# A change to a kernel

A Trainium2 kernel in Tile. Each change is traced through the code before it is run; then its result is given, and at the end why.

## The inputs

From the reference program:

~~~python
D_MODEL = 1024
BATCH = 1
SEQ = 512
DEPTH = 1
GRID_W = 64
NA_HEADS = 16
NA_HEAD_DIM = 64
ATTN_W = NA_HEADS * NA_HEAD_DIM
WIN_R = 8
WIN_C = 16
SSD_EXPAND = 2
D_INNER = SSD_EXPAND * D_MODEL
SSD_HEAD_DIM = 64
SSD_HEADS = D_INNER // SSD_HEAD_DIM
SSD_GROUPS = 8
HEADS_PER_GROUP = SSD_HEADS // SSD_GROUPS
D_STATE = 128
CONV_K = 5
CHUNK = 128
CONV_CH = D_INNER + 2 * SSD_GROUPS * D_STATE
NORM_GROUP = D_INNER // SSD_GROUPS
D_FF = 4 * D_MODEL
N_BRANCH = 2
N_IN = 3 * ATTN_W + D_INNER + CONV_CH + 2 * SSD_HEADS + N_BRANCH * D_MODEL
DN_ALPHA = (2 * DEPTH) ** 0.25
DN_BETA = (8 * DEPTH) ** -0.25
LN_EPS = 1e-5
RMS_EPS = 1e-5
kernel_name = "hybrid_natten_ssd_deepnorm_encoder"
~~~

The reference program's inputs, by name, type and shape:

~~~text
x: float32 [1, 512, 1024]
ln0_g: float32 [1024]
ln0_b: float32 [1024]
w_in: float32 [1, 1024, 11328]
conv_w: float32 [1, 5, 4096]
conv_b: float32 [1, 4096]
a_log: float32 [1, 2, 32]
dt_bias: float32 [1, 2, 32]
d_skip: float32 [1, 32]
ssd_norm_w: float32 [1, 2048]
rpb: float32 [1, 16, 15, 31]
w_attn_br: float32 [1, 1024, 1024]
w_ssd_br: float32 [1, 2048, 1024]
b_gate: float32 [1, 2048]
w_o: float32 [1, 1024, 1024]
ln1_g: float32 [1, 1024]
ln1_b: float32 [1, 1024]
w_ff1: float32 [1, 1024, 4096]
w_ff2: float32 [1, 4096, 1024]
ln2_g: float32 [1, 1024]
ln2_b: float32 [1, 1024]
~~~

## The kernel

This version passes the check below. Parts that the changes do not touch are left out, as marked.

~~~python
import heapq
import random
from contextlib import ExitStack
import numpy as np
import concourse.bass as bass
import concourse.tile as tile
from concourse import mybir
from concourse._compat import with_exitstack
F32 = mybir.dt.float32
F32R = mybir.dt.float32r
I32 = mybir.dt.int32
AF = mybir.ActivationFunctionType
# ... lines 13 to 16 left out
S = 512
D = 1024
NT = S // P
# ... lines 20 to 34 left out
BANKS = {"mm": 2, "tr": 2, "cb": 1, "yd": 1, "so": 2}
# ... lines 36 to 52 left out
LN0_BANKS = (("tr", "tr", "yd", "so"), ("tr", "tr", "yd", "tr"))
# ... lines 54 to 90 left out
class Plan:
# ... lines 92 to 94 left out
        self.tags, self.ops, self.tiles = tags, [], {}
# ... lines 96 to 113 left out
    def order(self, nudges=()):
# ... lines 115 to 134 left out
            o["tiles"] = sorted({k[0] for k in o["r"] + o["w"] if k[0] in self.tiles})
            for t in o["tiles"]:
# ... lines 137 to 139 left out
        first = {t: u[0] for t, u in users.items()}
        fixed = {}
        for t, u in users.items():
            tag = self.tiles[t].tag
            if tag in ("mm", "ws", "wh", "wl"):
                fixed.setdefault(tag, []).append(t)
        for tag, ts in fixed.items():
            ts.sort(key=lambda t: first[t])
            for a, b in zip(ts, ts[self.tags[tag]:]):
                pred[first[b]].update(users[a])
# ... lines 150 to 173 left out
        held = set()
# ... lines 175 to 184 left out
        waiting = [i for i in range(n) if not deg[i]]
# ... lines 186 to 192 left out
        while done < n:
# ... lines 194 to 203 left out
                for x in ops[i]["tiles"]:
# ... lines 205 to 218 left out
                    for x in o["tiles"]:
# ... lines 220 to 231 left out
                for x in o["tiles"]:
# ... lines 233 to 253 left out
            assert events or done >= n, "the plan is stuck"
# ... lines 255 to 260 left out
        at = {i: p for p, i in enumerate(order)}
        pred = [set(p) for p in self.pred]
        slots = {g: [None] * c for g, c in self.tags.items()}
        for i in order:
            for x in ops[i]["tiles"]:
# ... lines 266 to 280 left out
        for _ in range(n):
# ... lines 282 to 321 left out
def encoder_layer(ctx, tc, x, w_in, w_attn_br, w_ssd_br, w_o, w_ff1, w_ff2, pcols, rows64,
# ... lines 323 to 325 left out
        if dbg is not None and name in dbg:
            nc.sync.dma_start(dbg[name], ap)
    cp = ctx.enter_context(tc.tile_pool(name="cp", bufs=1))
    wp = ctx.enter_context(tc.tile_pool(name="wp", bufs=2))
    dp = ctx.enter_context(tc.tile_pool(name="dp", bufs=1, space=DRAM))
    psx = ctx.enter_context(tc.tile_pool(name="psx", bufs=1, space=PSUM))
    def split_weights(parts, nk, ncol, name, hi, lo, eng=nc.vector, pool=None, after=None):
        st = (pool or wp).tile([P, nk, ncol], F32, tag="ws", name=f"ws_{name}")
# ... lines 334 to 351 left out
            hi, lo = [pool.tile([P, nk, ncol], F32R, tag=n, name=f"{n}_{name}") for n in ("wh", "wl")]
# ... lines 353 to 386 left out
    ge = tc.tile_pool(name="ge", bufs=1, side="right", reuse_waits="tile")
# ... lines 388 to 400 left out
    def to_channels(xn, t0, nt, gcol, bcol, dsth, dstl, keep, name):
        for k in range(KD):
            tp = psx.tile([P, nt, P], F32, tag="tr", bufs=BANKS["tr"], name=f"tp_{name}_{k}")
# ... lines 404 to 412 left out
    def project(ps, w, col, width=P):
        wh, wl = w
        for k in range(KD):
            ins = mm3(ps, wh[:, k, col : col + width], wl[:, k, col : col + width], hTh[:, k, :],
                      hTl[:, k, :], k == 0, k == KD - 1)
        return ins
    def by_dir(t, c, g):
        return t[:, c, :].rearrange("p (d h) -> p d h", d=2)[:, :, g * HPG : (g + 1) * HPG]
    plan = Plan({"mm": BANKS["mm"], "tr": BANKS["tr"], "cb": BANKS["cb"], "yd": BANKS["yd"],
                 "so": BANKS["so"], "ws": 2, "wh": 2, "wl": 2, "cv": 6, "sz": 1, "btok": 1, "xtok": 1,
# ... lines 423 to 425 left out
    def bank(name, tag, shape):
        return plan.tile(name, tag, psx, shape, F32)
    def local(name, tag, shape, dtype=F32):
        return plan.tile(name, tag, sbp, shape, dtype)
    def slab(name, parts, nk, ncol, engs, shift=0):
        ws = plan.tile(f"ws_{name}", "ws", wp, [P, nk, ncol], F32)
        wh, wl = [plan.tile(f"{n}_{name}", n, wp, [P, 2112], F32R, lambda t: wide(t, nk, shift))
                  for n in ("wh", "wl")]
        c = 0
        keys = []
        for j, (src, r0, c0, n) in enumerate(parts):
            op("SP", 4.0 * n / ncol, lambda src=src, r0=r0, c0=c0, n=n, c=c: nc.sync.dma_start(
                ws()[:, :, c : c + n],
                src[r0 : r0 + nk * P, c0 : c0 + n].rearrange("(k p) c -> p k c", p=P)),
               r=[("behind", 0)], w=[(ws.name, j)], at=4.8 if name == "x0" else 4.4)
# ... lines 441 to 452 left out
    def load(key, us, dst, source, at=0.0):
        op("SP", us, lambda: nc.sync.dma_start(dst() if callable(dst) else dst, source),
           r=() if key[0] in (xts[0].name, xts[1].name) else [("behind", 0)], w=[key], at=at)
    xts = [plan.tile(f"xt{t}", "bc", sbp, [P, D], F32) for t in range(NT)]
    xns = [plan.tile(f"xn{t}", "gt", gep, [P, D], F32) for t in range(NT)]
# ... lines 458 to 462 left out
    op("POOL", 0.2, lambda: nc.gpsimd.tensor_copy(xts[2]()[:1, :1], xts[0]()[:1, :1]),
       r=[(xts[0].name, 0)], w=[(xts[2].name, 0), ("behind", 0)])
# ... lines 465 to 521 left out
    dtps = bank("ps_dt", "cb", [P, S])
# ... lines 523 to 525 left out
    for half in range(2):
        sl = slice(half * 256, (half + 1) * 256)
        tps = [bank(f"tp_h0_{half}_{i}", b, [P, 2, 2, P]) for i, b in enumerate(LN0_BANKS[half])]
# ... lines 529 to 565 left out
    op("SP", 1.1, load_cst, r=[("behind", 0)], w=[("cst", 0)], at=5.0)
# ... lines 567 to 581 left out
    tpd = bank("tp_dt", "tr", [P, NT, 64])
# ... lines 583 to 642 left out
    pcs = bank("pcs", "cb", [P, 2, NT, 64])
# ... lines 644 to 648 left out
    for d, (tri, tag) in enumerate(((tri_f, "yd"), (tri_b, "yd"))):
        pt = bank(f"ps_acsT{d}", tag, [P, S])
# ... lines 651 to 670 left out
        wh, wl = w
# ... lines 672 to 679 left out
    def conv(g, i, ps, ct):
        acc = local(f"cv{g}_{i}", "cv", [P, S])
        def tap(j):
            return pc[:, PC_CW + ct * 5 + j : PC_CW + ct * 5 + j + 1]
        op("ACT", 0.78, lambda: nc.scalar.activation(acc(), ps(), AF.Identity,
                                                     bias=pc[:, PC_CB + ct : PC_CB + ct + 1],
                                                     scale=tap(2)), r=[(ps.name, 0), (ps.name, 1)],
           w=[(acc.name, 0)])
        for j in (0, 1, 3, 4):
# ... lines 689 to 691 left out
            op("DVE", 0.75, lambda j=j, o=o, n=n: nc.vector.scalar_tensor_tensor(
                out=acc()[:, o], in0=ps()[:, n], scalar=tap(j), in1=acc()[:, o], op0=ALU.mult,
                op1=ALU.add), r=[(ps.name, 0), (ps.name, 1), (acc.name, 0)], w=[(acc.name, 0)])
        op("ACT", 0.64, lambda: nc.scalar.activation(acc(), acc(), AF.Silu), r=[(acc.name, 0)],
           w=[(acc.name, 0)], table="silu")
        return acc
    def ssd_project(g, wb, wx):
        parts = ((wb, 0, 16 + g), (wb, P, 24 + g), (wx, 0, 2 * g), (wx, P, 2 * g + 1))
        if g:
            out = []
            for i, (w, col, ct) in enumerate(parts):
                ps = bank(f"ps_x{g}_{i}", "mm", [P, S])
# ... lines 704 to 706 left out
        pss = [bank(f"ps_x0_{i}", tag, [P, S]) for i, tag in enumerate(("mm", "mm", "so", "so"))]
# ... lines 708 to 719 left out
    def z_project(g):
        wh, wl = slab(f"z{g}", [(w_in, 0, OFF_Z + g * 256, 256)], KD, 256, (nc.gpsimd, nc.gpsimd), 16)
        sz = local(f"sz{g}", "sz", [P, NT, 256])
        for c2 in range(2):
            ps = bank(f"ps_z{g}_{c2}", "mm", [P, 2, 256])
# ... lines 725 to 746 left out
    def ssd(g, bT, cT, x0, x1):
        xT = (x0, x1)
        hs = slice(g * HPG, (g + 1) * HPG)
        tpb = bank(f"tp_b{g}", "tr", [P, NT, P])
# ... lines 751 to 757 left out
        cb = bank(f"cb{g}", "cb", [P, NT, P])
        def f_cb():
            for c in range(NT):
                sl = slice(c * P, (c + 1) * P)
                nc.tensor.matmul(cb()[:, c, :], bT()[:, sl], cT()[:, sl], start=True, stop=True)
        op("PE", 0.9, f_cb, r=[(bT.name, 0), (cT.name, 0), ("amd", 0)], w=[(cb.name, 0)])
        xtok = local(f"xtok{g}", "xtok", [P, NT, 256])
        for c2 in range(2):
            tpx = bank(f"tp_x{g}_{c2}", "tr", [P, 2, 256])
# ... lines 767 to 778 left out
        for c in range(NT):
            op("DVE", 0.37, lambda c=c: nc.vector.tensor_tensor_reduce(
                out=junk(), in0=cb()[:, c, :], in1=ident, scale=1.0, scalar=0.0, op0=ALU.mult,
                op1=ALU.add, accum_out=cbd()[:, c : c + 1]), r=[(cb.name, 0)],
# ... lines 783 to 810 left out
        st = bank(f"st{g}_03", "so", [P, 2, 256])
# ... lines 812 to 819 left out
        for step, (src, dst, si, di) in enumerate((((2, 3), (4, -1), (2, 5), (4, 3)),
                                                   ((4, -1), (6, -5), (4, 3), (6, 1)))):
            st_ = bank(f"st{g}_{step}", "so", [P, 2, 256])
# ... lines 823 to 835 left out
        for c2 in range(2):
            cs = slice(2 * c2, 2 * c2 + 2)
            yd = bank(f"yd{g}_{c2}", "yd", [P, 2, 256])
            for c in (2 * c2, 2 * c2 + 1):
# ... lines 840 to 852 left out
                op("DVE", 0.69, lambda c=c, bc=bc: nc.vector.tensor_tensor(
                    out=bc()[:, 1], in0=bc()[:, 1], in1=cb()[:, c : c + 1, :].to_broadcast([P, HPG, P]),
                    op=ALU.mult), r=[(bc.name, 1), (cb.name, 0)], w=[(bc.name, 1)])
# ... lines 856 to 865 left out
            for c in (2 * c2, 2 * c2 + 1):
                ds = [d for d in range(2) if (c, d) not in ((0, 0), (3, 1))]
                yo = bank(f"yo{g}_{c}", "so", [P, 2, 256])
# ... lines 869 to 892 left out
    def gated_norm(g, yz, sz):
# ... lines 894 to 919 left out
        for _ in range(3):
# ... lines 921 to 938 left out
        for i in range(2):
            tpy = bank(f"tp_y{g}_{i}", "tr", [P, NT, P])
# ... lines 941 to 952 left out
    def ssd_branch(g, yh, yl):
        wh, wl = slab(f"sbr{g}", [(w_ssd_br, g * 256, 0, D)], 2, D, SBR_ENG)
        for d in range(KD):
            ps = bank(f"ps_sbr{g}_{d}", "mm", [P, S])
# ... lines 957 to 969 left out
    def behind(ins, other, why):
        tc.add_manual_dep(ins.ins, other.ins.name, mybir.DependencyInfo(
            mybir.DependencyClass.Sync, mybir.DependencyReason.DATA), reason=why)
    def merge_gates(d2, br, tags=None, after=None):
        wg = weights([(w_in, 0, OFF_G + br * D + d2 * 256, 256)], KD, 256, f"g{d2}_{br}")
        gt = gep.tile([P, 2, S], F32, tag="gt", bufs=4, name=f"gt{d2}_{br}")
        sig = []
        for j in range(2):
            d = 2 * d2 + j
            tag = tags[j] if tags else "mm"
# ... lines 980 to 983 left out
        if tags:
            for x in sig if after else sig[:1]:
                behind(x, after or done, "one change of the table")
        return gt
    def gate_ops(d2, br):
        wg = slab(f"g{d2}_{br}", [(w_in, 0, OFF_G + br * D + d2 * 256, 256)], KD, 256,
                  (nc.vector, nc.vector))
        gt = plan.tile(f"gt{d2}_{br}", "gt", gep, [P, 2, S], F32)
        for j in range(2):
            d = 2 * d2 + j
            ps = bank(f"ps_g{d}_{br}", "mm", [P, S])
# ... lines 995 to 1040 left out
    for s in range(2):
        pss = [psx.tile([P, 512], F32, tag=tag, bufs=BANKS[tag], name=f"ps_v{s}_{b}")
               for b, tag in enumerate(("so", "tr", "so", "tr"))]
# ... lines 1044 to 1057 left out
    at = tc.tile_pool(name="at", bufs=1, reuse_waits="tile")
# ... lines 1059 to 1069 left out
    for pr in range(NH // 2):
        wqk = weights([(w_in, 0, OFF_Q + pr * P, P), (w_in, 0, OFF_K + pr * P, P)], KD, 256, f"qk{pr}")
        psq = psx.tile([P, S], F32, tag="mm", bufs=BANKS["mm"], name=f"ps_q{pr}")
# ... lines 1073 to 1083 left out
        psk = psx.tile([P, S], F32, tag="mm", bufs=BANKS["mm"], name=f"ps_k{pr}")
# ... lines 1085 to 1093 left out
        for hh in range(2):
# ... lines 1095 to 1116 left out
            for m2 in range(2):
                pss = psx.tile([P, 2, 256], F32, tag="so", bufs=BANKS["so"], name=f"pss{h}_{m2}")
# ... lines 1119 to 1139 left out
            for b2 in range(2):
                tp = psx.tile([P, 2, 2, P], F32, tag="tr", bufs=BANKS["tr"], name=f"tp_p{h}_{b2}")
# ... lines 1142 to 1172 left out
        elif pr > 3:
            for k in (2 * (pr - 4), 2 * (pr - 4) + 1):
                ins = high(k)
    gates.append([merge_gates(1, 0, ("cb", "mm")), merge_gates(1, 1, ("mm", "cb"), last)])
# ... lines 1177 to 1180 left out
    for k in range(KD):
        low = nc.vector.tensor_tensor(out=aTl[k], in0=aT[:, k], in1=aTh[:, k].bitcast(F32),
                                      op=ALU.subtract)
        if 2 <= k < 6:
            behind(low, spread, "the last head's weights")
    ya = app.tile([P, KD, S], F32, tag="aT", name="ya")
    for d2 in range(4):
        wa = weights([(w_attn_br, 0, d2 * 256, 256)], KD, 256, f"abr{d2}",
                     nc.vector if d2 else nc.gpsimd,
                     after=(high_t.ins, high_t.ins) if d2 == 1 else None)
        tag = ("so", "mm")[d2 % 2]
        pss = [psx.tile([P, S], F32, tag=tag, bufs=BANKS[tag], name=f"ps_abr{2 * d2 + j}")
               for j in range(2)]
        def steps(j, ks, parts):
            ins = []
            for k in ks:
                w = [t[:, k, j * P : (j + 1) * P] for t in wa]
                for p, (u, v) in enumerate(((w[0], aTh[:, k, :]), (w[1], aTh[:, k, :]), (w[0], aTl[k]))):
                    if p in parts:
                        ins.append(nc.tensor.matmul(pss[j], u, v, start=k + p == 0,
                                                    stop=k == KD - 1 and p == 2))
            return ins
# ... lines 1203 to 1205 left out
        else:
            for j in range(2):
                steps(j, range(6), (0, 1))
            for j in range(2):
                behind(steps(j, range(6), (2,))[0], last, "the last head")
# ... lines 1211 to 1232 left out
    for d2 in range(4):
# ... lines 1234 to 1236 left out
        for j in range(2):
# ... lines 1238 to 1240 left out
            if d2 == 0:
                behind(gy, vdone, "the values")
# ... lines 1243 to 1254 left out
        r = gep.tile([P, D], F32, tag="gt", bufs=4, name=f"row{i}")
        nc.sync.dma_start(r, ln_rows[i].partition_broadcast(P))
        return r
    row1 = [row(2), row(3)]
# ... lines 1259 to 1261 left out
    fp = ctx.enter_context(tc.tile_pool(name="fp", bufs=1, reuse_waits="tile"))
    h1Th = fp.tile([P, KD, S], F32R, tag="h1Th", name="h1Th")
    h1Tl = fp.tile([P, KD, S], F32R, tag="h1Tl", name="h1Tl")
    acc = [fp.tile([P, D], F32, name=f"acc{t}") for t in range(NT)]
    h0.update({t: first_norm(t, acc[t], nc.gpsimd) for t in (2, 3)})
    w3p = ctx.enter_context(tc.tile_pool(name="w3", bufs=1, reuse_waits="tile"))
# ... lines 1268 to 1280 left out
        return [pool.tile(shape, F32R, tag=n, name=f"{n}_{name}") for n in ("wh3", "wl3")]
# ... lines 1282 to 1292 left out
    for t2 in range(2):
        toks = (2 * t2, 2 * t2 + 1)
        for c in range(2):
            cs = slice(c * 512, (c + 1) * 512)
            tag = ("mm", "so")[c]
# ... lines 1298 to 1305 left out
        if t2:
            early = []
            for s in range(2):
                w1 = weights([(w_ff1, 0, s * 256, 256)], KD, 256, f"f1_0_{s}", shift=16)
                for j in range(2):
                    tag = ("so", "yd", "cb", "so")[2 * s + j]
# ... lines 1312 to 1314 left out
        for t in toks:
            layer_norm_core(epp, h0[t], acc[t], f"1_{t}")
        if not t2:
            h1a = [gep.tile([P, 4, 256], F32, tag="gt", bufs=4, name=f"h1a{i}") for i in range(2)]
        keep = [h1b[:, k] if t2 else h1a[k // 4][:, k % 4] for k in range(KD)]
        to_channels([acc[t] for t in toks], toks[0], 2, PC_G1, PC_B1, h1Th, h1Tl, keep, f"h1_{t2}")
# ... lines 1321 to 1340 left out
    fap = ctx.enter_context(tc.tile_pool(name="fa", bufs=1, reuse_waits="tile"))
    NQ = D_FF // D
    gep.tile([P, 56], F32, name="ge_pad")
    pairs = [[gep.tile([P, 4, 256], F32R, tag="gt", bufs=4, name=f"sq{n}_{i}") for n in "hl"]
             for i in range(2)]
# ... lines 1346 to 1357 left out
    banks = [("so", "so"), ("yd", "cb"), ("tr", "tr")]
# ... lines 1359 to 1363 left out
    def ff2_strassen(h, q0, r2):
        np_ = len(r2)
        begun, made, fetched, first = set(), [0], [0], []
# ... lines 1367 to 1370 left out
        def block(name, i, n, c):
            t = raw(f"{h}_{name}_{c}")
            load = nc.gpsimd.dma_start(t, rows(i, n, c))
            if fetched[0] < 3 and h == 0:
                tc.add_manual_dep(load.ins, begin.ins.name, mybir.DependencyInfo(
                    mybir.DependencyClass.Sync, mybir.DependencyReason.DATA),
                    reason="behind the first quarter's squares")
# ... lines 1378 to 1383 left out
        def split(hi, lo, src):
            for x, k in zip(src, halves):
# ... lines 1386 to 1388 left out
                if first:
                    behind(low, first[-1], "the difference of squares first")
            first.clear()
            return hi, lo
        def left(name, c, x, y=None):
            def part(m, i, k):
                o = i * np_ + c
                return r2[o // 2][:, o % 2 * 4 : o % 2 * 4 + 4][:, k, m * 256 : (m + 1) * 256]
# ... lines 1397 to 1399 left out
                for i, k in enumerate(halves):
                    diff = nc.vector.tensor_tensor(out=t[:, k], in0=src[i], in1=part(*y, k),
                                                   op=ALU.subtract)
                src = [t[:, k] for k in halves]
            pair = pairs[made[0] % len(pairs)]
            made[0] += 1
            both = split(*pair, src)
            if y is not None:
                first.append(diff)
            return both
        def right(name, c, x):
            return split(*parts(f"f2_{h}_{name}_{c}", [P, 4, 512]), x)
        def product(n, ls, rs, *sums):
            pss = [psx.tile([P, 512], F32, tag=t, bufs=BANKS[t], name=f"ps_f2_{h}_{n}_{j}")
                   for j, t in enumerate(banks[made[0] // np_ % 3])]
            for c in range(np_):
                l, r = ls(c), rs(c)
                for k in range(4):
                    for j in range(2):
                        mm3(pss[j], l[0][:, k, j * P : (j + 1) * P], l[1][:, k, j * P : (j + 1) * P],
                            r[0][:, k], r[1][:, k], c + k == 0, c == np_ - 1 and k == 3)
                if c == np_ - 1:
                    for x in sums:
                        into(pss, *x)
                yield
        def into(pss, m, n, op=ALU.add):
            cs = slice(n * 512, (n + 1) * 512)
            for j, ps in enumerate(pss):
                o = acc[2 * m + j][:, cs]
                if q0 == 0 and (m, n) not in begun:
                    nc.vector.scalar_tensor_tensor(out=o, in0=o, scalar=ALPHA, in1=ps, op0=ALU.mult,
                                                   op1=op)
                else:
                    nc.vector.tensor_tensor(out=o, in0=o, in1=ps, op=op)
            begun.add((m, n))
        def total(name, x, y):
            return lambda c: right(name, c, plus(block(name, *x, c), *y, c))
        sub = ALU.subtract
        yield from product(3, lambda c: left("3", c, (0, 0)), total("3", (0, 1), (1, 1)),
                           (0, 1), (1, 1))
        yield from product(6, lambda c: left("6", c, (1, 0), (0, 0)), total("6", (0, 0), (0, 1)),
                           (1, 1))
        yield from product(2, lambda c: left("2", c, (1, 0), (1, 1)),
                           lambda c: right("2", c, block("2", 0, 0, c)), (1, 0), (1, 1, sub))
        yield from product(4, lambda c: left("4", c, (1, 1)), total("4", (1, 0), (0, 0)),
                           (1, 0), (0, 0))
        b11 = []
        def right1(c):
            if not c:
                b11.extend(block("5", 1, 1, i) for i in range(np_))
            t = raw(f"{h}_1_{c}")
            x = [t[:, k] for k in halves]
            for i in range(2):
                nc.scalar.activation(x[i], b11[c][i], AF.Copy, scale=-1.0)
            return right("1", c, plus(x, 0, 0, c))
        yield from product(1, lambda c: left("1", c, (0, 0), (1, 1)), right1, (1, 1), (0, 0))
        yield from product(5, lambda c: left("5", c, (0, 0), (0, 1)),
                           lambda c: right("5", c, b11[c]), (0, 0), (0, 1, sub))
        yield from product(7, lambda c: left("7", c, (0, 1), (1, 1)), total("7", (1, 0), (1, 1)),
                           (0, 0))
    def pair_weights(fq, s):
        ws = wp.tile([P, KD, 256], F32, tag="ws", name=f"ws_f1_{fq}_{s}")
        nc.sync.dma_start(ws, w_ff1[:, fq * D + s * 256 : fq * D + (s + 1) * 256].rearrange(
            "(k p) c -> p k c", p=P))
        (ah, al), (bh, bl) = [[t.rearrange("p k c -> p (k c)").rearrange(
            "p (b k c) -> p b k c", b=4, k=4) for t in parts(f"f1{x}_{fq}_{s}", [P, KD, 256])]
            for x in "ab"]
        w4 = ws.rearrange("p (h k) (n c) -> p h n k c", h=2, n=2)
        b11, b12, b21, b22 = w4[:, 0, 0], w4[:, 0, 1], w4[:, 1, 0], w4[:, 1, 1]
        def both(hi, lo, src):
            nc.scalar.activation(hi, src, AF.Copy)
            nc.vector.tensor_tensor(out=lo, in0=src, in1=hi.bitcast(F32), op=ALU.subtract)
        def diff(eng, out, x, y):
            eng.tensor_tensor(out=out, in0=x, in1=y, op=ALU.subtract)
        both(ah[:, 0:2], al[:, 0:2], w4[:, :, 0])
        both(ah[:, 2], al[:, 2], b22)
        diff(nc.vector, b11, b12, b11)
        diff(nc.gpsimd, b12, b22, b12)
        diff(nc.vector, b22, b22, b11)
        diff(nc.gpsimd, b21, b21, b22)
# ... lines 1480 to 1486 stand in the diff
            return [t[:, 4 * j : 4 * j + 4, i * 256 : (i + 1) * 256] for t in (h1Th, h1Tl)]
        def product(o, w, b, x):
            for k in range(4):
                mm3(o, w[0][:, b, k], w[1][:, b, k], x[0][:, k], x[1][:, k], not k, k == 3)
# ... lines 1491 to 1497 stand in the diff
        nc.scalar.activation(m1, p1[:, 0], AF.Copy)
        product(p26[:, 0], a, 1, plain(0, 1))
        product(p43[:, 1], a, 2, sums4[3])
        product(p75[:, 1], b, 0, sums4[0])
        product(p75[:, 0], b, 1, sums4[2])
        ins = nc.scalar.activation(m75, p75, AF.Copy)
        product(p26[:, 1], b, 3, sums4[1])
        nc.vector.tensor_tensor(out=out[:, 0:4:3], in0=p26, in1=m1.unsqueeze(1).to_broadcast([P, 2, 256]),
                                op=ALU.add)
        nc.gpsimd.tensor_tensor(out=x75, in0=m75, in1=out[:, 3:4].to_broadcast([P, 2, 256]), op=ALU.add)
        nc.gpsimd.tensor_tensor(out=out[:, 3], in0=x75[:, 1], in1=m75[:, 0], op=ALU.add)
        product(p43[:, 0], b, 2, plain(1, 1))
        nc.vector.tensor_tensor(out=out[:, 1:3], in0=p43, in1=x75, op=ALU.add)
        flat = out.rearrange("p q t -> p (q t)")
        nc.scalar.activation(flat, flat, AF.Relu)
        nc.scalar.activation(flat, flat, AF.Square)
        return ins
    def ff1_tile(fq, f, last):
        s, j = f // 2, f % 2
        if fq == 0 and s < 2:
            w1, ps = early[f]
            ff1_half(w1, j, ps, 1)
        else:
            if j == 0:
                slab[0] = split_weights([(w_ff1, 0, fq * D + s * 256, 256)], KD, 256, f"f1_{fq}_{s}",
                                        *parts(f"f1_{fq}_{s}", [P, KD, 256]))
            w1 = slab[0]
            ps = psx.tile([P, S], F32, tag="mm", bufs=BANKS["mm"], name=f"ps_f1_{fq}_{f}")
            for k in range(KD):
                mm3(ps, w1[0][:, k, j * P : (j + 1) * P], w1[1][:, k, j * P : (j + 1) * P],
                    h1Th[:, k, :], h1Tl[:, k, :], k == 0, k == KD - 1)
        rl = fap.tile([P, S], F32, tag="rl", bufs=2, name=f"rl{fq}_{f}")
        nc.scalar.activation(rl, ps, AF.Relu)
        if last:
            nc.vector.tensor_tensor(out=rl, in0=rl, in1=ps, op=ALU.mult)
            nc.scalar.activation(gh[:, f, :], rl, AF.Copy)
            return nc.vector.tensor_tensor(out=gl[:, f, :], in0=rl, in1=gh[:, f, :].bitcast(F32),
                                           op=ALU.subtract)
        return nc.scalar.activation(r2[fq][:, f, :], rl, AF.Square)
    slab = [None]
    def squares(name, dtype=F32):
        return fap.tile([P, KD, S], dtype, tag="r2", bufs=2, name=name)
    def third_squares(name, shape=[P, KD, S], dtype=F32):
        return ffp.tile(shape, dtype, tag="r2c", bufs=1, name=name)
# ... lines 1542 to 1570 stand in the diff
    for _ in run:
        pass
    gh, gl = squares("gh", F32R), squares("gl", F32R)
    run = ff2_strassen(1, 2, r2[2:])
    for f in range(0, KD, 2):
        ff1_tile(3, f, True)
        ff1_tile(3, f + 1, True)
        for _ in range(2):
            next(run, None)
    r0 = (NQ - 1) * D
    rest = third_squares("w2_4", [P, 2, 4, 512], F32R)
    slabs = [[split_weights([(w_ff2, r0 + k0 * P, i * 512, 512)], 4, 512, f"f2_3_{i}_{k0}", *x)
              for k0, x in y] for i, y in enumerate((
                  ((0, [fap.tile([P, 4, 512], F32R, tag="wr", bufs=2, name=f"w2{n}_0") for n in "hl"]),
                   (4, [rest[:, n] for n in range(2)])),
                  ((0, parts("f2_3_1_0", [P, 4, 512])), (4, parts("f2_3_1_4", [P, 4, 512])))))]
    row2 = [row(4), row(5)]
    for t in range(NT):
        ends = (0, 512, 768, D) if t == NT - 1 else (0, 512, D)
        st = ffp.tile([P, len(ends) - 1, 6], F32, tag=f"ln2_st{len(ends)}", bufs=2, name=f"ln2_st{t}")
        for i, (c0, c1) in enumerate(zip(ends, ends[1:])):
            ps = psx.tile([P, c1 - c0], F32, tag="mm", bufs=BANKS["mm"], name=f"ps_f2_3_{t}_{i}")
            cs = slice(c0 % 512, c0 % 512 + c1 - c0)
            for k0, w2 in zip((0, 4), slabs[c0 // 512]):
                ff2(ps, t, w2[0][:, :, cs], w2[1][:, :, cs], k0)
            nc.vector.tensor_tensor(out=acc[t][:, c0:c1], in0=ps, in1=acc[t][:, c0:c1], op=ALU.add)
            nc.vector.bn_stats(st[:, i, :], acc[t][:, c0:c1])
        mv = ffp.tile([P, 2], F32, tag="ln2_mv", bufs=2, name=f"ln2_mv{t}")
        nc.vector.bn_aggr(mv, st)
        r = root(ffp, mv[:, 1:2], f"2_{t}")
        for c in range(2):
            cs = slice(c * 512, (c + 1) * 512)
            nc.vector.scalar_tensor_tensor(out=acc[t][:, cs], in0=acc[t][:, cs], scalar=mv[:, 0:1],
                                           in1=row2[0][:, cs], op0=ALU.subtract, op1=ALU.mult)
        for i, (c0, c1) in enumerate(zip(ends, ends[1:])):
            nc.vector.scalar_tensor_tensor(out=acc[t][:, c0:c1], in0=acc[t][:, c0:c1], scalar=r,
                                           in1=row2[1][:, c0:c1], op0=ALU.mult, op1=ALU.add)
            (nc.scalar if i == 1 else nc.sync).dma_start(out[t * P : (t + 1) * P, c0:c1], acc[t][:, c0:c1])
    ge.__exit__(None, None, None)
def constants():
    i = np.arange(P)
    c = np.zeros((P, CC_N), np.float32)
    c[:, CC_ID : CC_ID + P] = np.eye(P)
    c[:, CC_TF : CC_TF + P] = i[:, None] <= i[None, :]
    c[:, CC_TB : CC_TB + P] = i[:, None] >= i[None, :]
    qi = 15 - i % 16
    for half in range(2):
        j = half * 16 + i % 16
        d = j[None, :] - qi[:, None]
        ok = (d >= 0) & (d <= 15)
        c[:, CC_MI + half * P : CC_MI + (half + 1) * P] = np.where(ok, 0.0, -1e30)
        ok = np.broadcast_to((qi[:, None] >= 8) == (half == 0), (P, P))
        c[:, CC_M0 + half * P : CC_M0 + (half + 1) * P] = np.where(ok, 0.0, -1e30)
    lm = np.broadcast_to((i[None, :] < i[:, None])[:, None, :], (P, HPG, P)).astype(np.int32)
    return c, np.ascontiguousarray(lm)
def lay_out(inp):
    def cols(v, n):
        return v.reshape(n, P).T
    a = {k: np.asarray(v) for k, v in inp.items()}
    cw = a["conv_w"][0].reshape(5, CT, P).transpose(2, 1, 0).reshape(P, CT * 5)
    pcols = np.concatenate(
        [cw, cols(a["conv_b"][0], CT), cols(a["b_gate"][0], 16), cols(a["ssd_norm_w"][0], 16),
         cols(a["ln0_g"], KD), cols(a["ln0_b"], KD), cols(a["ln1_g"][0], KD),
         cols(a["ln1_b"][0], KD)], axis=1)
    c, lm = constants()
    arrays = {
        "x": a["x"][0], "w_in": a["w_in"][0], "w_attn_br": a["w_attn_br"][0],
        "w_ssd_br": a["w_ssd_br"][0], "w_o": a["w_o"][0], "w_ff1": a["w_ff1"][0],
        "w_ff2": a["w_ff2"][0], "pcols": pcols,
        "rows64": np.concatenate([a["dt_bias"].reshape(1, 64), a["a_log"].reshape(1, 64)]),
        "d_skip": a["d_skip"][0],
        "ln_rows": np.stack([a["ln0_g"], a["ln0_b"], a["ln1_g"][0], a["ln1_b"][0], a["ln2_g"][0],
                             a["ln2_b"][0]]),
        "rpb_pad": np.pad(a["rpb"][0], ((0, 0), (0, 0), (8, RPB_W - 39))),
        "consts": c, "lmask": lm,
    }
    return {k: np.ascontiguousarray(v) for k, v in arrays.items()}
def kernel(**inputs):
    import concourse.bacc as bacc
    from concourse.bass_utils import run_bass_kernel_spmd
# ... lines 1651 to 1660 left out
~~~

## The check

Each version is built for the chip and then run in the instruction-level simulator with its race detector on. The run must end, and the outputs must be finite and agree with the reference within bounds. A version can fail by a data race, a semaphore race, a deadlock, NaN or inf, wrong values, a read of memory that it has not written, or a refusal by the build. The simulator fills memory that was never written with NaN and refuses most reads of bytes that still belong to an earlier tile. Tile gives a tile its slot at its first write; tiles of one tag take their slots in the order in which the code first writes them, while other ready work may be reordered; a deadlock over slots is found when the kernel is built. The race detector takes semaphore waits and drains, with what follows from them, as order. Queue order serves between TensorE's matmuls and transposes, except in the row-tile case below; on another engine it does not order a compute instruction's write after an earlier compute instruction's read, whatever the distance. It also counts as data races, when nothing orders them, two engines on one PSUM bank and 32-partition quadrant, reads included; two matmuls from different row tiles of one tiling mode into one bank and quadrant; and two Pool instructions in which different Q7 cores both read or both write the same 16 partitions, the cores being counted from each operand's start partition. A wait on an engine's compute instruction covers its earlier compute instructions. Most reads of SBUF or PSUM bytes last written under another tensor's name are refused, padding included.

## Change 1, to the kernel above

~~~diff
--- before.py
+++ after.py
@@ -1480,7 +1480,7 @@
         both(bh[:, 0:2], bl[:, 0:2], w4[:, 0])
         both(bh[:, 2:4], bl[:, 2:4], w4[:, 1])
         return (ah, al), (bh, bl)
-    def ff1_pair(fq, s, a, b):
+    def ff1_pair(fq, s, a, b, tag="so"):
         def bank(name, tag):
             return psx.tile([P, 2, 256], F32, tag=tag, bufs=BANKS[tag], name=f"ps_f1{name}_{fq}_{s}")
         def plain(i, j):
@@ -1491,7 +1491,7 @@
         sums4 = list(zip(sh, sl))
         u = gep.tile([P, 4, 256], F32, tag="gt", bufs=4, name=f"u_{fq}_{s}")
         out = r2[fq][:, 2 * s : 2 * s + 2].rearrange("p f t -> p (f t)").rearrange("p (q t) -> p q t", q=4)
-        p1, p26, p43, p75 = bank("1", "mm"), bank("26", "mm"), bank("43", "so"), bank("75", "tr")
+        p1, p26, p43, p75 = bank("1", "mm"), bank("26", "mm"), bank("43", tag), bank("75", "tr")
         m1 = fap.tile([P, S], F32, tag="rl", bufs=2, name=f"m1_{fq}_{s}")[:, :256]
         m75, x75 = u[:, 0:2], u[:, 2:4]
         product(p1[:, 0], a, 0, plain(0, 0))
@@ -1542,29 +1542,31 @@
     r2 = [squares(f"r2_{fq}") for fq in (1, 0)][::-1]
     fap.tile([P, S], F32, tag="rl", bufs=2, name="rl_place")
     fap.tile([P, 4, 512], F32, tag="wr", bufs=2, name="wr_place")
-    def affine(t, i):
-        return nc.vector.tensor_tensor(out=acc[t], in0=acc[t], in1=row1[i], op=(ALU.mult, ALU.add)[i])
+    def affine(t, i, first):
+        aff = nc.vector.tensor_tensor(out=acc[t], in0=acc[t], in1=row1[i], op=(ALU.mult, ALU.add)[i])
+        tc.add_manual_dep(aff.ins, first.ins.name, mybir.DependencyInfo(
+            mybir.DependencyClass.Sync, mybir.DependencyReason.DATA), reason="behind the first channels")
     for f in range(6):
-        ins = ff1_tile(0, f, False)
-        if f == 4:
-            fifth = ins
+        ff1_tile(0, f, False)
     order = [(0, 3), (1, 0), (1, 1), (1, 2), (1, 3)]
     ready = pair_weights(*order[0])
+    run = ff2_strassen(0, 0, r2)
     for n, (fq, s) in enumerate(order):
         w = ready
         if n + 1 < len(order):
             ready = pair_weights(*order[n + 1])
-        ins = ff1_pair(fq, s, *w)
+        else:
+            next(run)
+        ins = ff1_pair(fq, s, *w, "so" if n < 4 else "cb")
         if n == 1:
             begin = ins
-        for t, i in ((n - 1, 0), (n - 1, 1)) if n else ():
-            aff = affine(t, i)
+        for i in range(2) if n < 4 else ():
+            affine(n, i, ins)
     sp.__exit__(None, None, None)
     ffp = ctx.enter_context(tc.tile_pool(name="ffp", bufs=1, reuse_waits="tile"))
     r2.append(third_squares("r2_2"))
-    run = ff2_strassen(0, 0, r2[:2])
     for f in range(0, KD, 2):
-        for _ in range(3):
+        for _ in range(3 if f else 2):
             next(run)
         ff1_tile(2, f, False)
         ff1_tile(2, f + 1, False)
~~~

### Trace

1. The hunks in order.
- `ff1_pair(fq, s, a, b, tag="so")` gains a tag. `p43` takes its bank from it.
- `affine(t, i, first)` adds a Sync edge from each affine instruction to `first`. It touches `acc[t]` and `row1[i]`.
- `fifth` is no longer assigned.
- `run = ff2_strassen(0, 0, r2)` moves ahead of the pair loop and gets the list itself, not `r2[:2]`.
- At n = 4, `next(run)` runs before the last pair, and that pair's `p43` goes to "cb". This touches "so", "cb", "gt", raw weights and wh/wl.
- Affines run for n = 0..3 with t = n, after pair n, where they ran for t = n-1 at n = 1..4.
- The first `ff1_tile(2, ...)` step draws 2 times from `run`, later ones 3.

2. The list. `ff2_strassen` is a generator, so `np_ = len(r2)` runs at the first `next`, at n = 4. Could it see three entries? `r2.append(third_squares("r2_2"))` comes after the loop and the list then holds r2_0 and r2_1, so `np_` is 2. Afterwards `o = i * np_ + c` covers 0..3 and `r2[o // 2]` is entry 0 or 1, so the appended entry is never reached. `r2[2:]`, taken later for the second run, still has the same content.

3. Draw count. Seven products with np_ = 2 give 14 yields. Before: 4 x 3 = 12 draws, then `for _ in run`. Now: 1 + 2 + 3 x 3 = 12, then the drain. No `StopIteration` reaches a bare `next`.

4. Names at the first draw. `block` uses `begin.ins`. `begin = ins` is set at n = 1, three trips earlier, and `ff1_pair` returns the activation that writes `m75`. `pairs` and `banks` are defined above. `raw` and `parts` are left out. Printed placeholders `wr_place`, of [P, 4, 512] in `fap`, match the shape of a raw weight block, and `third_squares` is the one printed helper that needs `ffp` in this stretch; it is not called by the first draw. `fifth` has no printed reader, in the hunk or elsewhere; an unseen reader cannot be judged.

5. Data read by the first draw. Product 3, c = 0, calls `left("3", 0, (0, 0))`: o = 0, so `r2[0]` blocks 0..3, tokens 0..255. These are written by `ff1_tile(0, 0..3, False)` before the loop. No second operand, so no temporary and nothing in `first`. The right side is `total("3", (0, 1), (1, 1))`, weights only. The second draw, c = 1, reads blocks 4..7 of `r2[0]`: 4 and 5 from the tiles, 6 and 7 from pair n = 0, which is order entry (0, 3). Product 6 reads `r2[1]`, at the third draw, after all pairs. Every block is written under its own name before its read.

6. PSUM "so", two slots. `made[0]` is 0 when product 3 takes banks, so `banks[0]` = ("so", "so"). Both are held from the first draw to the `into` at c = 1 in the second draw. Would pair 4 then starve? With the old tag its `p43` would be first written after both products' banks. Now it asks for "cb". The "so" users before are `p43` of n = 2 and n = 3, each last read by the DVE write of `out[:, 1:3]`, which precedes the draw. Both slots come free without anything from product 3.

7. PSUM "cb", one slot. Its earlier user is the early ff1 tile with tags ("so", "yd", "cb", "so")[2], f = 2, read by `ff1_tile(0, 2, False)` before the loop. Pair 4 writes it and reads it in the same call. The next user is product 6, `made[0] // 2 % 3` = 1, ("yd", "cb"), in the third draw. The shape [P, 2, 256] fp32 is 2 KiB, one bank. The accumulation of product 3 stays open in "so" while pair 4 runs in "mm", "cb" and "tr". The Trainium skill's PSUM page says a first matmul clears bits over its own bank and the quadrants written only, so the open sums survive.

8. Tag "gt", four slots. First writes run: row1 x2, h1a x2, u0, u1, u2, u3, sqh0, sql0, u4, sqh1, sql1. The old order had u4 before sqh0. Does the swap close a cycle? row1 holds two slots until affine(3), which waits for `ins` of pair 3. u3 only needs one of the two slots that u0..u2 cycle through, so pair 3 is not blocked by row1. Then sqh0 and sql0 take slots freed by u2, u3 or row1. The pair-0 tiles stay live through the whole product. u4 needs one further slot: live are sqh0, sql0 and at most what is finishing, and row1 is done. sqh1 and sql1 come in the second draw; they need u4 and everything earlier gone, and u4's last read is the `p43` sum inside pair 4. The peak after that is four.

9. Could sqh0 or sql0, now ahead of u4, wait on pair 4? They are written from `r2[0]` blocks 0..3 by a split whose extra edge applies only `if first:`, which is empty. They need no right-hand weights. So u4 can always be reached.

10. Weight parts. At n = 4 the live ones are a and b of pair 4, then `parts("f2_0_3_0")`. The sequence of `parts` calls is the same as before: five pair calls, then f2, since `next` stands where no `pair_weights` was called. If the buffers are full, the f2 tile waits for an earlier pair's matmuls, at worst pair 4's. Does pair 4 wait for the f2 matmuls in turn? Its banks are in "mm", "cb" and "tr", its u slot follows only sqh0 and sql0, and m1 uses "rl", which product 3 does not take in the printed lines. No edge goes back. Other ready work may pass the blocked f2 writes, so pair 4 proceeds.

11. Raw loads. The gpsimd DMAs for c = 0 wait on `begin`, the pair 1 activation, which depends on nothing from n = 4. They precede pair 4's gpsimd adds without needing them. Moving them earlier keeps the raw sequence unchanged.

12. Affines. `affine(n, 0, ins)` and `affine(n, 1, ins)` form `acc * g`, then `+ b`, once per t in 0..3, four tokens tiles in all. `ins` is earlier in the program, so the Sync edge is forward. The `into` for product 3 reads `acc[0]`..`acc[3]` in the second draw, after every affine, and Tile tracks that as a write then read. The earlier reads of `acc[t]` in `to_channels` are tracked the same way. The operands are SBUF fp32, both full 128 partitions, thus one quadrant start.

13. Pools. `sp.__exit__` still follows the last pair, and the first draw's visible allocations are in `psx` and existing tiles. `ffp` opens afterwards and its `reuse_waits="tile"` covers the former users. No tile grows.

14. Weighing. No printed line gives a fault. The riskiest access is the first write of sqh0 and sql0 ahead of u4 in "gt", together with both "so" banks held over pair 4. It is closed by row1 ending at n = 3 and by `"so" if n < 4 else "cb"`. The remaining doubt is an unseen reader of `fifth` and the hidden `raw`. The forecast is that the version passes.

Verdict before the run: it passes the check (chance of passing: 85 in 100).

### Result

The version passed the check. It also gave the right result on a Trainium2 chip.

## Why change 1 passed

A near version deadlocked:

~~~text
DeadlockException: Deadlock detected!
Tile ps_f143_1_3_8929 (needed by I-8957, InstMatmult from kernel.py::358) is waiting for a slot of tag 'so' of pool 'psx' (bufs=2); all of that tag's slots are held by ps_f2_0_3_0_8886, ps_f2_0_3_1_8887.
Tile w2r_0_2_0_9230 (needed by I-9231, InstDMACopy from kernel.py::1373) is waiting for a slot of tag 'ws' of pool 'wp' (bufs=2); all of that tag's slots are held by w2r_0_3_1_9033, ws_f1_2_0_9116.
Tile wh3_f2_0_3_1_9037 (needed by I-9039, InstActivation from kernel.py::1386) is waiting for a slot of tag 'wh3' of pool 'w3' (bufs=1); all of that tag's slots are held by wh3_f1a_1_3_8770.
[cut]
~~~

From that version to this one:

~~~diff
--- before.py
+++ after.py
@@ -1481,5 +1481,5 @@
         both(bh[:, 2:4], bl[:, 2:4], w4[:, 1])
         return (ah, al), (bh, bl)
-    def ff1_pair(fq, s, a, b):
+    def ff1_pair(fq, s, a, b, tag="so"):
         def bank(name, tag):
             return psx.tile([P, 2, 256], F32, tag=tag, bufs=BANKS[tag], name=f"ps_f1{name}_{fq}_{s}")
@@ -1492,5 +1492,5 @@
         u = gep.tile([P, 4, 256], F32, tag="gt", bufs=4, name=f"u_{fq}_{s}")
         out = r2[fq][:, 2 * s : 2 * s + 2].rearrange("p f t -> p (f t)").rearrange("p (q t) -> p q t", q=4)
-        p1, p26, p43, p75 = bank("1", "mm"), bank("26", "mm"), bank("43", "so"), bank("75", "tr")
+        p1, p26, p43, p75 = bank("1", "mm"), bank("26", "mm"), bank("43", tag), bank("75", "tr")
         m1 = fap.tile([P, S], F32, tag="rl", bufs=2, name=f"m1_{fq}_{s}")[:, :256]
         m75, x75 = u[:, 0:2], u[:, 2:4]
@@ -1558,5 +1558,5 @@
         else:
             next(run)
-        ins = ff1_pair(fq, s, *w)
+        ins = ff1_pair(fq, s, *w, "so" if n < 4 else "cb")
         if n == 1:
             begin = ins
~~~

The danger is the first draw of product 3 ahead of the last pair. At that draw `banks[made[0] // np_ % 3]` is ("so", "so"), so product 3 takes both "so" banks. They come free only after `into`, which runs at c = 1.

In the near version the last pair's `p43` also asked for "so". The message shows `ps_f143_1_3` waiting while `ps_f2_0_3_0` and `ps_f2_0_3_1` hold both slots. It also shows `wh3_f2_0_3_1`, the c = 1 weights, waiting for the single "wh3" slot held by `wh3_f1a_1_3`. That tile is the last pair's `a`, still needed by `product(p43[:, 1], a, 2, sums4[3])`. So the bank waits for the c = 1 weights, and those wait for the bank. The `w2r_0_2_0` wait on "ws" is likely a consequence; the output is cut.

The line that prevents this is `ff1_pair(fq, s, *w, "so" if n < 4 else "cb")`. "cb" has one slot. Its previous printed user is the early ff1 tile f = 2, read before the loop, and its next is product 6 at the third draw. The last pair can then finish, which frees "wh3" for c = 1. The rule, that a slot comes free only when its tile's users are done, comes from the message and Tile's stated behaviour.

The trace in hindsight. The forecast was right. Step 6 decided it: both "so" banks are held to the second draw and `p43` goes to "cb". It left out the "wh3" wait that closes the near version's cycle; step 10 came near it and saw no edge back.
Step 5 is false: "Product 6 reads `r2[1]`, at the third draw". Its operands (1, 0) and (0, 0) both have i = 0, so o = c and it reads `r2[0]`; `r2[1]` is first read by product 2, at the fifth draw.
Step 8 is false: sqh1 and sql1 "need u4 and everything earlier gone". sqh0 and sql0 stay, sqh1 takes the fourth slot beside u4, and only sql1 needs u4's.
Steps 4, 10 and 11 rested partly on the left-out `raw` and `parts`; the message puts `w2r` tiles in "ws" of `wp` and gives "wh3" one slot.

To carry over. When a generator step that takes PSUM banks is drawn ahead of other work, list the slots it keeps across its `yield`, and check that the work in between needs none of them while holding a weight slot that the next step needs.
